# A change to a kernel

A Trainium2 kernel in raw Bass. Each change is traced through the code before it is run; then its result is given, and at the end why.

## The inputs

From the reference program:

~~~python
D_MODEL = 1024
BATCH = 1
SEQ = 512
DEPTH = 1
DEC_BATCH = 8
DEC_SEQ = 8
PAST_LEN = 4096
PAGE_SIZE = 128
M_HEADS = 4
M_DK = D_MODEL // 8
M_DV = D_MODEL // M_HEADS
G_HEADS = 4
G_DK = D_MODEL // 8
G_DV = D_MODEL // G_HEADS
G_RANK = 16
G_TAU = 16.0
D_FF = 2688
CONV_W = 3
PLE_DIM = 256
CHUNK = 64
EPS = 1e-6
MQK_W = M_HEADS * M_DK
MV_W = M_HEADS * M_DV
GK_W = G_HEADS * G_DK
GV_W = G_HEADS * G_DV
IN_SIZES = [MQK_W, MQK_W, MV_W, M_HEADS, M_HEADS, MV_W,
            GK_W, GK_W, GV_W, G_RANK, GV_W,
            D_MODEL, D_MODEL]
N_IN = sum(IN_SIZES)
SPLIT_IDX = [int(v) for v in np.cumsum(IN_SIZES)[:-1]]
kernel_name = "mlstm_gla_gated_hybrid_step"
_drawn_inputs = setup_inputs
def setup_inputs(seed: int = 0) -> dict:
    key = jax.random.key(seed)
    ks = iter(jax.random.split(key, 40))
    def nrm(shape, scale):
        return jax.random.normal(next(ks), shape, jnp.float32) * scale
    def gain(shape):
        return 1.0 + nrm(shape, 0.05)
    d = {}
    d['x_prompt'] = nrm((BATCH, SEQ, D_MODEL), 1.0)
    d['x_sample'] = nrm((DEC_BATCH, DEC_SEQ, D_MODEL), 1.0)
    d['state_mlstm_C'] = nrm((DEPTH, DEC_BATCH, M_HEADS, M_DK, M_DV), 0.05)
    d['state_mlstm_n'] = nrm((DEPTH, DEC_BATCH, M_HEADS, M_DK), 0.5)
    d['state_mlstm_m'] = nrm((DEPTH, DEC_BATCH, M_HEADS), 1.0)
    d['state_gla_S'] = nrm((DEPTH, DEC_BATCH, G_HEADS, G_DK, G_DV), 0.1)
    d['state_ffn_conv'] = nrm((DEPTH, DEC_BATCH, CONV_W - 1, D_FF), 1.0)
    d['p_prompt'] = nrm((DEPTH, BATCH, SEQ, PLE_DIM), 1.0)
    d['p_sample'] = nrm((DEPTH, DEC_BATCH, DEC_SEQ, PLE_DIM), 1.0)
    d['norm_mix_g'] = gain((DEPTH, D_MODEL))
    d['w_in'] = nrm((DEPTH, D_MODEL, N_IN), D_MODEL ** -0.5)
    d['b_mi'] = nrm((DEPTH, M_HEADS), 0.1)
    d['b_mf'] = jnp.linspace(3.0, 6.0, M_HEADS, dtype=jnp.float32)[None, :] + nrm((DEPTH, M_HEADS), 0.1)
    d['g_mnorm'] = gain((DEPTH, MV_W))
    d['w_lr2'] = nrm((DEPTH, G_RANK, GK_W), G_RANK ** -0.5)
    d['b_lr2'] = nrm((DEPTH, GK_W), 0.1)
    d['g_gnorm'] = gain((DEPTH, GV_W))
    d['w_pa'] = nrm((DEPTH, MV_W, D_MODEL), MV_W ** -0.5)
    d['w_pb'] = nrm((DEPTH, GV_W, D_MODEL), GV_W ** -0.5)
    d['w_o'] = nrm((DEPTH, D_MODEL, D_MODEL), 0.5 * D_MODEL ** -0.5)
    d['norm_ffn_g'] = gain((DEPTH, D_MODEL))
    d['w_up'] = nrm((DEPTH, D_MODEL, 2 * D_FF), D_MODEL ** -0.5)
    d['conv_w'] = nrm((DEPTH, CONV_W, D_FF), CONV_W ** -0.5)
    d['conv_b'] = nrm((DEPTH, D_FF), 0.02)
    d['w_down'] = nrm((DEPTH, D_FF, D_MODEL), 0.5 * D_FF ** -0.5)
    d['norm_ple_g'] = gain((DEPTH, D_MODEL))
    d['w_ple_gate'] = nrm((DEPTH, D_MODEL, D_MODEL), D_MODEL ** -0.5)
    d['w_ple_proj'] = nrm((DEPTH, PLE_DIM, D_MODEL), 0.5 * PLE_DIM ** -0.5)
    d['final_norm_g'] = gain((D_MODEL,))
    return d
def setup_inputs(seed=0):
    import zlib
    import numpy as np
    out = dict(_drawn_inputs(seed))
    spreads = {}
    factors = {'g_mnorm': 7.476, 'g_gnorm': 6.989, 'conv_b': 8.0, 'norm_ple_g': 133.857}
    for name, (base, spread) in spreads.items():
        noise = np.random.default_rng([zlib.crc32(name.encode()), seed]).standard_normal(out[name].shape)
        drawn = base * np.exp(spread * noise) if base else spread * noise
        out[name] = __import__('jax').numpy.asarray(drawn.astype(out[name].dtype))
    for name, factor in factors.items():
        out[name] = (out[name] * factor).astype(out[name].dtype)
    return out
~~~

## The kernel

This version passes the check below. Parts that the changes do not touch are left out, as marked.

~~~python
from contextlib import ExitStack
import numpy as np
import concourse.bass as bass
from concourse import mybir
F32 = mybir.dt.float32
F32R = mybir.dt.float32r
I8 = mybir.dt.int8
ALU = mybir.AluOpType
ACT = mybir.ActivationFunctionType
P = 128
D = 1024
KT = D // P
TP, NB, LS = 512, 8, 8
TS = NB * LS
T = TP + TS
HALF = T // 2
H = 4
DK, DV = 128, 256
L = 128
NC = TP // L
FF = 2688
FT = FF // P
PLE = 256
PK = PLE // P
RANK = 16
TAU = 16.0
EPS = 1e-6
NY_POOL = 3
NGT = 4
V_BY_VECTOR = {"mv": (1, 3), "gv": (0, 1, 3)}
UW = 2048
NORM_MIX, NORM_M, NORM_G, NORM_FFN, NORM_PLE, NORM_OUT = range(6)
PROMPT_LEVELS = [64, 32, 16, 8, 4, 2, 1]
SAMPLE_LEVELS = [4, 2, 1]
ZMO, ZGG, ZGA, ZGB = 0, 8, 16, 24
def chunk_span(c):
    return (c * L, L) if c < NC else (TP, TS)
def plan():
    units = [("misc", 0)]
    units += [("mq", i) for i in range(2)] + [("mk", i) for i in range(2)] + [("mv", i) for i in range(4)]
    units += [("gq", i) for i in range(2)] + [("gk", i) for i in range(2)] + [("gv", i) for i in range(4)]
    units += [(n, i) for n in ("mo", "gg", "ga", "gb") for i in range(4)]
    units += [(n, i) for n in ("pa", "pb", "wo") for i in range(4)]
    units += [("up", i) for i in range(FT)] + [("down", i) for i in range(2 * KT)]
    units += [("pproj", 0)] + [("pgate", i) for i in range(6)]
    at = {x: n for n, x in enumerate(units)}
    sched = [("norm_in",)]
    def unit(kind, i, after=None, before=()):
        u = at[(kind, i)]
        sched.append(("unit", u))
        sched.extend(before)
        for n in range(2 if kind == "pgate" else len(tiles_of(kind, i))):
            sched.append(("tile", u, n))
            sched.extend((after or {}).get(n, ()))
    def units_of(kind, n, after):
        for i in range(n):
            unit(kind, i, {0: after.get(2 * i, ()), 1: after.get(2 * i + 1, ())})
# ... lines 58 to 78 left out
        kind, i = ("mo", 2 * c) if c < 2 else ("gg", 2 * c - 4)
        unit(kind, i, {n: units_of_gate[n] for n in range(2)})
        unit(kind, i + 1, {n: units_of_gate[2 + n] for n in range(2)})
    units_of("ga", 4, {0: [("gkt", NC), ("lev", NC, 0), ("lpre", NC, 1), ("sload", 2)],
                       1: [("lev", NC, 1), ("tnorm", "m", NC)],
                       2: [("hpre", "g", 0), ("tnorm", "g", NC - 1)],
                       3: [("hout", "g", 0), ("hk", "g", 0, 0)], 4: [("hk", "g", 0, 1)],
                       5: [("hk", "g", 0, 2), ("bt", "m", 0)], 6: [("hk", "g", 0, 3)],
                       7: [("sload", 3), ("hpre", "g", 1), ("bt", "m", 1)]})
    units_of("gb", 4, {0: [("hout", "g", 1), ("hk", "g", 1, 0)], 1: [("hk", "g", 1, 1), ("bt", "m", 2)],
                       2: [("hk", "g", 1, 2), ("tnorm", "g", NC)], 3: [("hk", "g", 1, 3), ("bt", "m", 3)],
                       4: [("bt", "m", 4), ("bt", "m", 5)], 5: [("bt", "m", 6)], 6: [("bt", "m", 7)],
                       7: [("bt", "g", 0)]})
    units_of("pa", 4, {n: [("bt", "g", n + 1)] for n in range(7)})
    units_of("pb", 4, {})
    units_of("wo", 4, {})
    for i in range(FT):
        unit("up", i, before=(("rsum", 1), ("rspread", 1)) if i == 0 else ())
    for i in range(2 * KT):
        unit("down", i)
    unit("pproj", 0, {KT - 2: [("rsum", 2)]}, )
    out = {10: [("rsum", 3)], 12: [("rspread", 3)] + [("yout", n) for n in range(3)],
           13: [("yout", n) for n in range(3, 6)], 14: [("yout", 6), ("yout", 7)]}
    for i in range(4):
        unit("pgate", i, {n: out.get(2 * i + n, ()) for n in range(2)}, before=(("rspread", 2),) if i == 0 else ())
    for i in (2, 3):
        for n in (2, 3):
            g = 2 * i + n + 2
            sched.append(("tile", at[("pgate", i)], n))
            sched.extend(out.get(g, ()))
        if i == 2:
            sched.append(("split", at[("pgate", 4)]))
    for i in (4, 5):
        unit("pgate", i, {n: out.get(2 * i + 4 + n, ()) for n in range(2)})
    sched += [("rsum", 4), ("rspread", 4)]
    return units, sched
MID = {("misc", 0, 0): {KT: ("rsum", 0)}, ("mq", 0, 0): {5: ("rspread", 0)},
       ("up", 0, 0): {KT - 1: ("rsum", 1)}, ("up", 0, 1): {4: ("rspread", 1)},
       ("pgate", 0, 0): {KT: ("rspread", 2)}}
SPANS = [(2 * L, T), (0, 2 * L)]
PLE_ORDER = [(0, n) for n in range(KT)] + [(1, (n + 4) % KT) for n in range(KT)]
def chunks_of(n):
    return {3: (2, 3, 4), 4: (0, 1)}.get(n, tuple(range(NC + 1)))
def levels_of(c, g):
    return (PROMPT_LEVELS if c < NC else SAMPLE_LEVELS)[2 * g:2 * g + 2]
def tiles_of(kind, i):
    if kind == "misc":
        return [("misc", 0)]
    if kind in ("mv", "gv"):
        return [(kind, (i, c)) for c in range(NC + 1)]
    if kind == "up":
        return [("gate", i), ("val", i)]
    if kind == "down":
        return [("down", i // 2)] if i % 2 else []
    if kind == "pproj":
        return [("pproj", n) for n in range(KT)]
    if kind == "pgate":
        return [("pgate", g) for g in {0: (0, 1), 1: (2, 3), 2: (4, 5, 8, 9), 3: (6, 7, 10, 11),
                                       4: (12, 13), 5: (14, 15)}[i]]
    return [(kind, 2 * i), (kind, 2 * i + 1)]
def aux_jobs(stage):
    if stage[0] in ("rsum", "gkt"):
        return 1 + (stage[0] == "gkt")
    if stage[0] in ("rspread", "bt", "la"):
        return 1 if stage in (("rspread", 3), ("rspread", 4)) else 2
    if stage[0] == "rows":
        return 3 if stage[1] == 3 else 0
    if stage[0] == "m1":
        return 4
    if stage[0] in ("m2", "gout"):
        return 2 * H
    if stage[0] == "lev":
        return len(levels_of(*stage[1:]))
    if stage[0] in ("hout", "hk"):
        return 1 if stage[0] == "hout" else 4
    return 0
def build(nc, ins, outs):
    units, sched = plan()
    tile_at, job_at, nt, nj = {}, {}, 0, 0
    bank_of, use_of, bank0 = [], [], 0
    tiles_until = {}
    for s in sched:
        if s[0] == "unit":
            tile_at[s] = nt
        elif s[0] == "tile":
            tile_at[s] = nt
# ... lines 165 to 173 left out
    zs = nc.dram_tensor("gate_scratch", [32, P, T], F32).ap()
    hs = nc.dram_tensor("residual_scratch", [KT, P, T], F32).ap()
    with ExitStack() as ctx:
        base = 16512
        where = [base]
        def at(name, shape, dt, offset):
            return nc.alloc_sbuf_tensor_at(name, shape, dt, offset=offset)
        def put(name, shape, dt=F32):
            n = int(np.prod(shape[1:])) * (1 if dt == I8 else 4)
            t = at(name, shape, dt, where[0])
            where[0] += (n + 31) // 32 * 32
            return t
        ident = put("ident", [P, P])
        ones = put("ones", [P, P])
# ... lines 188 to 190 left out
        gains = put("gains", [P, 6, KT])
# ... lines 192 to 205 left out
        X = where[0]
# ... lines 207 to 209 left out
        VM = X + 36864
        vm = at("vm", [P, NC + 1, H, DV + 1], F32, VM)
        xT = at("xT", fm, F32, VM)
        VG = VM + 20576
# ... lines 214 to 220 left out
        QM = VG + 20480
# ... lines 222 to 228 left out
        QG = QM + 18432
# ... lines 230 to 233 left out
        ST = QG + 18432
# ... lines 235 to 243 left out
        QB = G0 + 8192
# ... lines 245 to 250 left out
        MK = QB + 6400 + 1056
# ... lines 252 to 255 left out
        SM = MK + 6912
# ... lines 257 to 278 left out
        FS = X + 36864 + 2 * FT * T * 4
        GW = 2 + TP + NB * (2 + LS)
# ... lines 281 to 287 left out
        rsv = at("rsv", [P, T], F32, FS + 16416)
        convout = at("convout", [P, FT, 2 + 2 * NB], F32, FS + 18720)
        sqp = [sq2, af]
        h2 = at("h2", fm, F32, X)
        h3 = at("h3", fm, F32, X + 18432)
# ... lines 293 to 299 left out
        yt = at("yt", fm, F32, X + 36864 * 3 + 4608)
        ps = ctx.enter_context(nc.psum_tensor("ps", [P, 2, 2, 512], F32))
        aux = ctx.enter_context(nc.psum_tensor("aux", [P, 4, 512], F32))
        def sem(name):
            return ctx.enter_context(nc.semaphore(name))
        def sems(name, n):
            return [sem(f"{name}{i}") for i in range(n)]
# ... lines 307 to 312 left out
        aux_ready = sem("aux_ready")
# ... lines 314 to 330 left out
        rs_ready = sem("rs_ready")
# ... lines 332 to 403 left out
        h3_sq = sem("h3_sq")
# ... lines 405 to 407 left out
        y_ready = sem("y_ready")
        y_out = sem("y_out")
        block = ctx.enter_context(nc.Block())
        def two(ap):
            return ap.rearrange("p (a b) -> p a b", a=2)
        def tile(t):
            return ps[:, t % 2, :, 0:HALF]
        def bcast(ap, n, where_):
            shape = list(ap.shape)
            return ap.unsqueeze(where_).broadcast_to(shape[:where_] + [n] + shape[where_:])
        def f32(ap):
            return ap.bitcast(F32)
        def pair_no(which, p):
            return 2 * (which == "g") + p
        ST_LOADED = [16, 80, 96, 160]
        def hm_of(x, k):
            return x[k // 4][:, k % 4, :]
        def half_of(e):
            return slice(TS * e, TS * (e + 1))
# ... lines 427 to 437 left out
        def xl_buffer(c, g, n):
            return (xl01[:, 0], xl01[:, 1], xl2[:, 0], xl3[:, 0])[2 * (g % 2) + n]
        @block.sync
        def _(sp):
            sp.dma_start(gains[:, :, :], ins["gains"]).then_inc(gains_in, 16)
            for u, (kind, i) in enumerate(units):
                s = u % 2
# ... lines 445 to 451 left out
                else:
# ... lines 453 to 469 left out
                    else:
                        sp.dma_start(wraw[:, s, :], ins[src][i % 4 if kind == "pgate" else i, :, :]).then_inc(raw_in[s], 16)
            for g, (a, n) in enumerate(PLE_ORDER[:KT + NY_POOL]):
                sp.wait_ge(yp_ready if a else y_ready, g - a * KT + 1)
                lo, hi = SPANS[a]
                sp.dma_start(outs["yT"][:, n, lo:hi], yt[:, n, lo:hi]).then_inc(y_out, 16)
        NCONST = 12 * 16
        def raw_count(u):
            return 16 * (u // 2 + 1)
        def width(u):
            kind, i = units[u]
            if kind == "misc":
                return KT * P
            if kind == "down":
                return 11 * P if i % 2 == 0 else 10 * P
            return UW
        def used(eng, u):
            kind, i = units[u]
            if kind == "down" and i % 2 == 0:
                eng.wait_ge(half_done, i // 2 + 1)
            else:
                eng.wait_ge(tile_ready, tiles_until[u])
        @block.gpsimd
        def _(pool):
            pool.wait_ge(rs_ready, 5)
            lo, hi = SPANS[1]
            for k, (_, n) in enumerate(PLE_ORDER[KT:KT + NY_POOL]):
                pool.wait_ge(y_pre, k + 1)
                nc.gpsimd.tensor_tensor(yt[:, n, lo:hi], yt[:, n, lo:hi], rsv[:, lo:hi], ALU.mult)\
                    .then_inc(yp_ready, 1)
        @block.tensor
        def _(pe):
            def bank(j):
                if use_of[j] > 1:
                    pe.wait_ge(aux_free[bank_of[j]], use_of[j] - 1)
                return aux[:, bank_of[j], :]
            def slot(t):
                if t >= 2:
                    pe.wait_ge(tile_free[t % 2], t // 2)
            def rsum(n):
                pe.wait_ge(sq_sum, n + 1)
                src, b = acc if n else acc0, bank(job_at[("rsum", n)])
                for c in chunks_of(n):
                    t0, ln = chunk_span(c)
                    mm = nc.tensor.matmul(b[0:ln, c:c + 1], src[:, t0:t0 + ln], ones[:, 0:1], start=True, stop=True)
                mm.then_inc(aux_ready, 1)
            def rspread(n):
                pe.wait_ge(rs_diag, n + 1)
                j, d = job_at[("rspread", n)], vrs if n else sq[:, 1]
                if n >= 3:
                    b, (lo, hi) = bank(j), SPANS[n - 3]
                    full = min(hi, TP)
                    mm = nc.tensor.matmul(b[:, 0:full - lo], ones[:, :], d[:, lo:full], start=True, stop=True)
                    if hi > TP:
                        mm = nc.tensor.matmul(b[:, TP - lo:hi - lo], ones[0:TS, :], d[0:TS, TP:], start=True, stop=True)
                    mm.then_inc(aux_ready, 1)
                    return
                nc.tensor.matmul(bank(j), ones[:, :], d[:, 0:TP], start=True, stop=True).then_inc(aux_ready, 1)
                nc.tensor.matmul(bank(j + 1)[:, 0:TS], ones[0:TS, :], d[0:TS, TP:], start=True, stop=True)\
                    .then_inc(aux_ready, 1)
            def rows_of(x):
                return lambda k: x[:, k, :]
            def mid_stage(s):
                (rsum if s[0] == "rsum" else rspread)(s[1])
            def product(t, blocks, hi, lo, s, start=True, stop=True, ready=None, mid={}, low_part=None):
                for n, (col, k) in enumerate(blocks):
                    if n in mid:
                        mid_stage(mid[n])
                    if ready:
                        for q, before in ready:
                            pe.wait_ge(q, before + k + 1)
                    first, last = start and n == 0, stop and n == len(blocks) - 1
                    wh, wl = whi[:, s, col:col + P], wlo[:, s, col:col + P]
                    for x, w, f, e in ((hi, wh, first, False), (lo, wh, False, False), (hi, wl, False, last)):
                        if w is wl and low_part:
                            continue
                        for a in range(2):
                            mm = nc.tensor.matmul(ps[:, t % 2, a, 0:HALF], w, x(k)[:, a * HALF:(a + 1) * HALF],
# ... lines 548 to 586 left out
            for s in sched:
# ... lines 588 to 646 left out
                elif s[0] == "bt":
# ... lines 648 to 653 left out
                    for c in range(NC):
                        mm = nc.tensor.transpose(b[:, c * L:(c + 1) * L], v[:, c, hd, c0:c0 + P], ident[:, :])
                    mm.then_inc(aux_ready, 1)
                    nc.tensor.transpose(bank(j + 1)[:, 0:TS], v[rows, NC, 2 + hd // 2, c0:c0 + P], ident[rows, rows])\
                        .then_inc(aux_ready, 1)
                elif s[0] == "rsum" and s[1] >= 2:
                    rsum(s[1])
                elif s[0] == "rspread" and s[1] >= 3:
                    rspread(s[1])
                elif s[0] == "rows" and s[1] == 3:
# ... lines 664 to 666 left out
                    for c in range(NC):
                        mm = nc.tensor.transpose(b[:, c * P:(c + 1) * P], rr[:, c * L:(c + 1) * L], ident[:, :])
                    mm.then_inc(aux_ready, 1)
                    b = bank(j + 1)
                    nc.tensor.transpose(b[0:TS, 0:P], rr[:, TP:T], ident[:, :]).then_inc(aux_ready, 1)
                    b = bank(j + 2)
                    n = NC + NB
                    for h in range(H):
                        mm = nc.tensor.matmul(b[:, h * n:(h + 1) * n], sel[:, h, :], rowc[:, 4, :],
                                              start=True, stop=True)
                    mm.then_inc(aux_ready, 1)
                elif s[0] == "m1":
                    c = s[1]
                    t0, ln = chunk_span(c)
                    b = bank(j)
                    for h in range(H):
                        mm = nc.tensor.matmul(b[:, h * ln:(h + 1) * ln], sel[:, h, :], r1[:, t0:t0 + ln],
                                              start=True, stop=True)
                    mm.then_inc(aux_ready, 1)
                    b = bank(j + 1)
                    for h in range(H):
                        mm = nc.tensor.matmul(b[:, h * ln:(h + 1) * ln], sel[:, h, :], ri[:, t0:t0 + ln],
                                              start=True, stop=True)
                    mm.then_inc(aux_ready, 1)
                    if c == 0:
                        pe.wait_ge(fm_ready, 2 * H)
                    b = bank(j + 2)
                    for h in range(H):
                        mm = nc.tensor.transpose(b[0:ln, h * P:(h + 1) * P], mk[:, h, t0:t0 + ln], ident[:, :])
                    mm.then_inc(aux_ready, 1)
                    b = bank(j + 3)
                    for h in range(H):
                        mm = nc.tensor.matmul(b[0:ln, h * ln:(h + 1) * ln], mk[:, h, t0:t0 + ln],
                                              mq[:, h, t0:t0 + ln], start=True, stop=True)
                    mm.then_inc(aux_ready, 1)
                elif s[0] == "m2":
                    c = s[1]
# ... lines 704 to 811 left out
        def _(dve):
            V = nc.vector
            n_step = [0]
            def link(ins):
                n_step[0] += 1
                ins.then_inc(dve_step, 1)
                dve.wait_ge(dve_step, n_step[0])
            def job(j):
                dve.wait_ge(aux_ready, j + 1)
                return aux[:, bank_of[j], :]
            def free(ins, j):
                ins.then_inc(aux_free[bank_of[j]], 1)
# ... lines 824 to 834 left out
            def lo_part(u):
                s, n = u % 2, width(u)
                dve.wait_ge(split_hi, u + 1)
                V.tensor_tensor(wlo[:, s, 0:n], wraw[:, s, 0:n], f32(whi[:, s, 0:n]), ALU.subtract)\
                    .then_inc(split_lo, 1)
            def rsum(n, j):
                ms, y, t = stat[:, 0, :], rscol[:, :] if n == 0 else stat[:, 1, :], stat[:, 2, :]
                b = job(j)
                c0, c1 = chunks_of(n)[0], min(chunks_of(n)[-1] + 1, NC)
                i = V.tensor_scalar(ms[:, c0:c1], b[:, c0:c1], 1.0 / D, EPS, ALU.mult, ALU.add)
                if NC in chunks_of(n):
                    i = V.tensor_scalar(ms[0:TS, NC:], b[0:TS, NC:NC + 1], 1.0 / D, EPS, ALU.mult, ALU.add)
                free(i, j)
                dve.wait_ge(aux_free[bank_of[j]], use_of[j])
                dve.sem_inc(ms_ready, 1)
                dve.wait_ge(ms_root, n + 1)
                link(V.reciprocal(y, y))
                link(V.scalar_tensor_tensor(t, y, -0.5, y, ALU.mult, ALU.mult))
                link(V.tensor_tensor(t, t, ms, ALU.mult))
                link(V.scalar_tensor_tensor(y, t, 1.5, y, ALU.add, ALU.mult))
                if n == 0:
                    dve.wait_ge(ident_in, 16)
                d = vrs if n else sq[:, 1]
                i = V.tensor_tensor(d[:, c0 * P:c1 * P].rearrange("p (c s) -> p c s", s=P),
                                    bcast(ident[:, :], c1 - c0, 1), bcast(y[:, c0:c1], P, 2), ALU.mult)
                if NC in chunks_of(n):
                    i = V.tensor_scalar(d[0:TS, TP:], ident[0:TS, 0:TS], y[0:TS, NC:NC + 1], None, ALU.mult)
                i.then_inc(rs_diag, 1)
            def rspread(n, j):
                out = rsv if n else rs
                if n >= 3:
                    lo, hi = SPANS[n - 3]
                    free(V.tensor_copy(out[:, lo:hi], job(j)[:, 0:hi - lo]), j)
                    dve.wait_ge(aux_free[bank_of[j]], use_of[j])
                    dve.sem_inc(rs_ready, 1)
                    return
                free(V.tensor_copy(out[:, 0:TP], job(j)), j)
                i = V.tensor_copy(out[:, TP:], job(j + 1)[:, 0:TS])
                free(i, j + 1)
                for a in range(2):
                    dve.wait_ge(aux_free[bank_of[j + a]], use_of[j + a])
                dve.sem_inc(rs_ready, 1)
            def split_lo_of(dst, src, hi, done):
                V.tensor_tensor(dst, src, f32(hi), ALU.subtract).then_inc(done, 1)
            def add_square(n, x):
                if n == 0:
                    link(V.tensor_tensor(acc[:, :], x, x, ALU.mult))
                else:
                    link(V.tensor_tensor(sq2[:, :], x, x, ALU.mult))
                    i = V.tensor_tensor(acc[:, :], acc[:, :], sq2[:, :], ALU.add)
                    if n == KT - 1:
                        i.then_inc(sq_sum, 1)
                    else:
                        link(i)
            def evac(kind, i, t):
# ... lines 890 to 906 left out
                elif kind in ("mo", "gg", "ga", "gb"):
                    k = ng["stg"]
                    ng["stg"] += 1
                    if k >= 2:
                        dve.wait_ge(stg_out[k % 2], 16 * (k // 2))
                    V.tensor_tensor(two(stg[:, k % 2, :]), full, two(rs[:, :]), ALU.mult).then_inc(fr, 1)
                elif kind == "pa":
                    g = gt_take()
                    V.tensor_tensor(two(merged[:, i, :]), full, two(gt[:, g % NGT, :]), ALU.mult).then_inc(fr, 1)
                    dve.wait_ge(fr, t // 2 + 1)
                    dve.sem_inc(gt_used, 1)
                elif kind == "pb":
# ... lines 919 to 921 left out
                    g = gt_take()
                    V.tensor_tensor(two(gt[:, g % NGT, :]), full, two(gt[:, g % NGT, :]), ALU.mult).then_inc(fr, 1)
                    dve.wait_ge(fr, t // 2 + 1)
                    link(V.tensor_tensor(merged[:, i, :], merged[:, i, :], gt[:, g % NGT, :], ALU.add))
# ... lines 926 to 929 left out
                elif kind == "wo":
# ... lines 931 to 933 left out
                    x = hst[:, i % 2, :]
                    V.tensor_tensor(two(x), full, two(xr[:, i % 2, :]), ALU.add).then_inc(fr, 1)
                    dve.wait_ge(fr, t // 2 + 1)
                    dve.sem_inc(h_pre, 1)
# ... lines 938 to 941 left out
                elif kind == "gate":
# ... lines 943 to 952 left out
                    V.tensor_tensor(tail[:, :, 2:], p1[:, n1:HALF].rearrange("p (b s) -> p b s", s=LS),
                                    rsv[:, TP:].rearrange("p (b s) -> p b s", s=LS), ALU.mult).then_inc(fr, 1)
                    dve.wait_ge(fr, t // 2 + 1)
                    dve.sem_inc(ff_g, 1)
# ... lines 957 to 962 left out
                elif kind == "val":
                    V.tensor_tensor(two(vrs[:, :]), full, two(rsv[:, :]), ALU.mult).then_inc(fr, 1)
                    dve.wait_ge(ff_sg, i + 1)
                    link(V.tensor_tensor(cv[:, 2:], cv[:, 2:], sg[:, 2:], ALU.mult))
# ... lines 967 to 974 left out
                elif kind == "down":
# ... lines 976 to 980 left out
                    x = h2[:, i, :]
                    V.tensor_tensor(two(x), full, two(x), ALU.add).then_inc(fr, 1)
                    dve.wait_ge(fr, t // 2 + 1)
                    dve.sem_inc(h2_new, 1)
                    add_square(i, x)
                elif kind == "pproj":
                    V.tensor_copy(two(pj[:, i, :]), full).then_inc(fr, 1)
                    dve.wait_ge(fr, t // 2 + 1)
                    dve.wait_ge(e_hi, i + 1)
                    V.scalar_tensor_tensor(elo[:, i, :], h2[:, i, :], gains[:, NORM_PLE, i:i + 1],
                                           f32(ehi[:, i, :]), ALU.mult, ALU.subtract).then_inc(e_lo, 1)
                elif kind == "pgate":
                    g, (lo, hi) = i, SPANS[PLE_ORDER[i][0]]
                    if g >= 2:
                        dve.wait_ge(h3_new, g - 1)
                    V.tensor_tensor(sgp[:, g % 2, 0:hi - lo], ps[:, t % 2, 0, 0:hi - lo], rsv[:, lo:hi], ALU.mult)\
                        .then_inc(fr, 1)
                    dve.wait_ge(fr, t // 2 + 1)
                    dve.sem_inc(pg_pre, 1)
                    if g >= 1:
                        merge_ple(g - 1)
                    if g >= 2:
                        sum_square(g - 2)
                    if g == 2 * KT - 1:
                        merge_ple(g)
                        sum_square(g - 1)
                        sum_square(g)
            def merge_ple(g):
                n, (lo, hi) = PLE_ORDER[g][1], SPANS[g // KT]
                x = sgp[:, g % 2, 0:hi - lo]
                dve.wait_ge(pg_sig, g + 1)
                link(V.tensor_tensor(x, x, pj[:, n, lo:hi], ALU.mult))
                V.tensor_tensor(h3[:, n, lo:hi], x, h2[:, n, lo:hi], ALU.add).then_inc(h3_new, 1)
            def sum_square(g):
                n, (lo, hi) = g % KT, SPANS[g // KT]
                dve.wait_ge(h3_sq, g + 1)
                x = sqp[g % 2][:, lo:hi]
                if n == 0:
                    i = V.tensor_copy(acc[:, lo:hi], x)
                else:
                    i = V.tensor_tensor(acc[:, lo:hi], acc[:, lo:hi], x, ALU.add)
                if n == KT - 1:
                    i.then_inc(sq_sum, 1)
                else:
                    i.then_inc(sq_used, 1)
                    dve.wait_ge(sq_used, g - g // KT + 1)
            def gt_take():
                k = ng["gt"]
                ng["gt"] += 1
                dve.wait_ge(gt_sig, k + 1)
                return k
            def tnorm(which, c):
                n = ng["tn"]
                ng["tn"] += 1
                hn = H if c < NC else 2
                v = (vm if which == "m" else vg)[:, c, H - hn:H, :]
                S = [nsm[:, k, 0:hn] for k in range(6)]
                mean, var = nmv[:, 0:hn, 0], nmv[:, 0:hn, 1]
                dve.wait_ge(h_out, h_out_of[(which, c)])
                for h in range(hn):
                    i = V.bn_stats(nstat[:, h, :], v[:, h, 0:DV])
                link(i)
                for h in range(hn):
                    i = V.bn_aggr(nmv[:, h, :], nstat[:, h, :])
                link(i)
                if which == "m":
                    link(V.scalar_tensor_tensor(S[0], v[:, :, DV], -1.0, v[:, :, DV], ALU.mult, ALU.max))
                    link(V.tensor_tensor(S[0], S[0], colT[:, c, 2, :] if c < NC else colS[:, :], ALU.max))
# ... lines 1049 to 1070 left out
            for s in sched:
# ... lines 1072 to 1092 left out
                        lo_part(u + 1)
                elif s[0] == "split":
                    lo_part(s[1])
                elif s[0] == "tile":
                    kind, i = tiles_of(*units[s[1]])[s[2]]
                    if kind not in ("mv", "gv"):
                        evac(kind, i, t)
                    elif i[1] in V_BY_VECTOR[kind]:
                        h, c = i
                        if kind == "gv" and h == 0:
                            dve.wait_ge(cp_out, 16)
                            dve.wait_ge(aux_ready, job_at[("m1", NC)] + 4)
                        dve.wait_ge(tile_ready, t + 1)
                        dst = vm[:, c, h, 0:DV] if kind == "mv" else vg[:, c, h, :]
                        V.tensor_scalar(dst, ps[:, t % 2, 0, 0:DV], rscol[:, c:c + 1], None, ALU.mult)\
                            .then_inc(tile_free[t % 2], 1)
                        dve.wait_ge(tile_free[t % 2], t // 2 + 1)
                        dve.sem_inc(v_ready, 1)
                elif s[0] == "rsum":
                    rsum(s[1], j)
                elif s[0] == "rspread":
                    rspread(s[1], j)
                    if s[1] == 4:
                        lo, hi = SPANS[1]
                        for _, n in PLE_ORDER[KT + NY_POOL:]:
                            V.scalar_tensor_tensor(yt[:, n, lo:hi], h3[:, n, lo:hi], gains[:, NORM_OUT, n:n + 1],
                                                   rsv[:, lo:hi], ALU.mult, ALU.mult).then_inc(y_ready, 1)
                elif s[0] == "yout":
                    n, (lo, hi) = s[1], SPANS[0]
                    V.scalar_tensor_tensor(yt[:, n, lo:hi], h3[:, n, lo:hi], gains[:, NORM_OUT, n:n + 1],
                                           rsv[:, lo:hi], ALU.mult, ALU.mult).then_inc(y_ready, 1)
                elif s[0] == "rows" and s[1] == 0:
                    dve.wait_ge(const_in, NCONST)
                    R = [x[:, :] for x in rowt]
                    V.tensor_copy(cmask[:, :, :], cmaskf[:, :, :])
                    link(V.memset(rr[:, :], 0.0))
                    V.tensor_scalar(R[ROW_LI], R[ROW_LI], bgate[:, 0:1], None, ALU.add)
                    link(V.tensor_scalar(R[ROW_XF], R[ROW_XF], bgate[:, 1:2], None, ALU.add))
                    V.scalar_tensor_tensor(R[ROW_T], R[ROW_XF], -1.0, R[ROW_XF], ALU.mult, ALU.max)\
                        .then_inc(row_abs, 1)
                elif s[0] == "rows" and s[1] == 1:
                    dve.wait_ge(row_ln, 1)
                    link(V.scalar_tensor_tensor(R[ROW_LF], R[ROW_XF], 0.0, R[ROW_T], ALU.min, ALU.subtract))
                    V.tensor_tensor_scan(R[ROW_B], reset[0:H, :], R[ROW_LF], 0.0, ALU.mult, ALU.add)
                    V.tensor_copy(R[ROW_D0], R[ROW_LF])
                    V.tensor_copy(R[ROW_D1], R[ROW_LI])
                    link(V.tensor_tensor(rowc[:, 0, 0:NB], R[ROW_LF][:, TP:T:LS], m0[:, :], ALU.add))
                    V.memset(R[ROW_D0][:, TP:T:LS], -3.0e38)
                    link(V.tensor_tensor(R[ROW_D1][:, TP:T:LS], rowc[:, 0, 0:NB], R[ROW_LI][:, TP:T:LS], ALU.max))
                    link(V.tensor_tensor_scan(R[ROW_M], R[ROW_D0], R[ROW_D1], 0.0, ALU.add, ALU.max))
                elif s[0] == "rows" and s[1] == 2:
                    V.memset(rowc[:, 1, 0:1], 0.0)
# ... lines 1145 to 1156 left out
                    def spread(dst, row, k):
                        for lo, hi, n, w, c0 in ((0, TP, NC, L, 0), (TP, T, NB, LS, NC)):
                            V.tensor_tensor(dst[:, lo:hi].rearrange("p (c s) -> p c s", s=w),
                                            row[:, lo:hi].rearrange("p (c s) -> p c s", s=w),
                                            bcast(rowc[:, k, c0:c0 + n], w, 2), ALU.add)
# ... lines 1162 to 1166 left out
                elif s[0] == "rows":
# ... lines 1168 to 1178 left out
                    free(V.tensor_copy(carry[:, :, :].rearrange("p h c -> p (h c)"), b[:, 0:H * (NC + NB)]), j + 2)
                    dve.wait_ge(aux_free[bank_of[j + 2]], use_of[j + 2])
                elif s[0] == "m1":
                    c = s[1]
                    t0, ln = chunk_span(c)
                    def hv(x, n=ln):
                        return x.rearrange("p (h s) -> p h s", h=H)
# ... lines 1186 to 1190 left out
                    free(i, j)
                    dve.wait_ge(aux_free[bank_of[j]], use_of[j])
                    dve.sem_inc(p_pre, 1)
                    b = job(j + 1)
                    i = V.tensor_tensor(qt[:, :, 0:ln], mq[:, :, t0:t0 + ln], hv(b[:, 0:H * ln]), ALU.mult)
                    free(i, j + 1)
                    dve.wait_ge(aux_free[bank_of[j + 1]], use_of[j + 1])
                    dve.sem_inc(qt_ready, 1)
                    b = job(j + 2)
# ... lines 1200 to 1205 left out
                    free(i, j + 2)
                    dve.wait_ge(aux_free[bank_of[j + 2]], use_of[j + 2])
                    dve.sem_inc(kt_ready, 1)
                    b = job(j + 3)
# ... lines 1210 to 1216 left out
                    free(i, j + 3)
                    dve.wait_ge(aux_free[bank_of[j + 3]], use_of[j + 3])
                    dve.sem_inc(at_ready, 1)
                elif s[0] == "m2":
                    c = s[1]
                    for h in range(H):
# ... lines 1223 to 1229 left out
                        free(i, j + h)
                        dve.wait_ge(aux_free[bank_of[j + h]], use_of[j + h])
                        dve.sem_inc(c_ready, 1)
                    if c == NC - 1:
                        V.tensor_copy(nout[:, :, NB], cst[:, 0, :, DV]).then_inc(c_ready, 1)
                elif s[0] == "la":
                    h = s[1]
                    for a in range(2):
# ... lines 1238 to 1240 left out
                        free(i, j + a)
                    dve.wait_ge(aux_free[bank_of[j + 1]], use_of[j + 1])
                    V.scalar_tensor_tensor(stg[:, h % 2, :], cum[:, h, :], -1.0, cum[:, h, :], ALU.mult, ALU.max)\
                        .then_inc(la_abs, 1)
# ... lines 1245 to 1251 left out
                elif s[0] == "gpre":
# ... lines 1253 to 1255 left out
                    cc = cum[:, :, t0:t0 + ln]
                    dve.wait_ge(aux_ready, j)
                    if c == 0:
                        dve.wait_ge(cum_ready, H)
# ... lines 1260 to 1322 left out
                        def late(x):
                            return x.rearrange("p h (b s) -> p h b s", s=2 * w)[:, :, :, w:]
# ... lines 1325 to 1422 left out
        def _(act):
            A = nc.scalar
            n_step = [0]
            def link(ins):
                n_step[0] += 1
                ins.then_inc(act_step, 1)
                act.wait_ge(act_step, n_step[0])
            def hi_part(u):
                s, n = u % 2, width(u)
                act.wait_ge(raw_in[s], raw_count(u))
                if u >= 2:
                    used(act, u - 2)
                A.activation(whi[:, s, 0:n], wraw[:, s, 0:n], ACT.Copy).then_inc(split_hi, 1)
            def root(src, dst, done):
                A.activation(dst, src, ACT.Sqrt).then_inc(done, 1)
            gate_use = []
            for s in sched:
# ... lines 1440 to 1445 left out
            def gate_load():
                k = ng["gl"]
                if k >= len(gate_use):
                    return
                ng["gl"] += 1
                if k >= NGT:
                    act.wait_ge(gt_used, k - NGT + 1)
                z = gate_use[k][0]
                act.wait_ge(stg_out[z % 2], 16 * (z // 2 + 1))
                act.dma_start(gt[:, k % NGT, :], zs[z, :, :]).then_inc(gt_in[k % NGT], 16)
            def gate_sigmoid():
                k = ng["gt"]
                ng["gt"] += 1
                act.wait_ge(gt_in[k % NGT], 16 * (k // NGT + 1))
                silu = gate_use[k][1]
                if silu:
                    m = sum(x[1] for x in gate_use[:k])
                    if m:
                        act.wait_ge(silu_used, m)
                A.activation(sgt[:, :] if silu else gt[:, k % NGT, :], gt[:, k % NGT, :], ACT.Sigmoid).then_inc(gt_sig, 1)
            def square(g):
                n, (lo, hi) = PLE_ORDER[g][1], SPANS[g // KT]
                act.wait_ge(h3_new, g + 1)
                if g >= 2:
# ... lines 1470 to 1472 left out
                    else:
                        act.wait_ge(sq_used, m - m // KT + 1)
                A.activation(sqp[g % 2][:, lo:hi], h3[:, n, lo:hi], ACT.Square).then_inc(h3_sq, 1)
                if 0 <= g - KT < NY_POOL:
                    A.activation(yt[:, n, lo:hi], h3[:, n, lo:hi], ACT.Copy,
                                 scale=gains[:, NORM_OUT, n:n + 1]).then_inc(y_pre, 1)
            def state_load(q):
                if q == 2:
                    act.wait_ge(st_out[0], 16 * 8)
                    act.wait_ge(cp_out, 32)
                src = ins["C_in"] if q < 2 else ins["S_in"]
                for e in range(2):
                    act.dma_start(st[e][:, :, 0:DV], src[2 * (q % 2) + e, :, :, :]).then_inc(st_in[e], 16)
            def state_reload(q, i):
                src = ins["C_in"] if q < 2 else ins["S_in"]
                for e in range(2):
                    act.wait_ge(st_out[e], 16 * (4 * (q - 1) + i + 1))
                    act.dma_start(st[e][:, i:NB:4, 0:DV], src[2 * (q % 2) + e, :, i:NB:4, :]).then_inc(st_in[e], 16)
            def copy_out(j, dst, src_p, wd):
                act.wait_ge(aux_ready, j + 1)
                i = A.activation(dst, aux[0:src_p, bank_of[j], 0:wd], ACT.Copy)
                i.then_inc(aux_free[bank_of[j]], 1)
                act.wait_ge(aux_free[bank_of[j]], use_of[j])
                act.sem_inc(h_out, 1)
            for n in range(4):
                act.dma_start(xT[:, 2 * n:2 * n + 2, :], ins["xT"][:, 2 * n:2 * n + 2, :]).then_inc(x_in[n], 16)
            act.wait_ge(gains_in, 16)
            for s in sched:
# ... lines 1501 to 1519 left out
                elif s[0] == "tile":
                    kind, i = tiles_of(*units[s[1]])[s[2]]
                    tt = t
                    if kind in ("mv", "gv"):
# ... lines 1524 to 1533 left out
                        if kind == "gv" and h == 0 and c == 2:
                            act.wait_ge(cp_out, 16)
                            act.wait_ge(aux_ready, job_at[("m1", NC)] + 4)
                        if kind == "mv" and h == 1 and c == 0:
                            state_load(0)
# ... lines 1539 to 1550 left out
                    elif kind in ("pa", "pb"):
                        gate_sigmoid()
                        if kind == "pb":
                            act.wait_ge(mg_pre, i + 1)
                            A.activation(mghi[:, i, :], merged[:, i, :], ACT.Copy).then_inc(mg_hi, 1)
                        if kind == "pb" and i == KT - 1:
                            act.wait_ge(mg_lo, KT)
# ... lines 1558 to 1560 left out
                    elif kind == "wo":
# ... lines 1562 to 1565 left out
                        A.activation(ahi[:, i, :], hst[:, i % 2, :], ACT.Copy,
                                     scale=gains[:, NORM_FFN, i:i + 1]).then_inc(c_hi, 1)
                    elif kind == "gate":
                        act.wait_ge(ff_g, 2 * i + 1)
                        A.activation(convout[:, i, 0:2], gbuf[:, TP:TP + 2], ACT.Copy)
                        A.activation(convout[:, i, 2:].rearrange("p (b s) -> p b s", s=2),
                                     gbuf[:, 2 + TP:].rearrange("p (b s) -> p b s", s=2 + LS)[:, :, LS:],
                                     ACT.Copy).then_inc(ff_g, 1)
                        act.wait_ge(ff_cv, i + 1)
                        A.activation(sg[:, 2:], cv[:, 2:], ACT.Sigmoid).then_inc(ff_sg, 1)
                    elif kind == "val":
                        act.wait_ge(ff_pre, i + 1)
                        if i == 0:
                            act.wait_ge(hs_out[0], 16 * KT // 2)
                            act.wait_ge(hs_out[1], 16 * KT // 2)
                        A.activation(achi[:, i, :], af[:, :], ACT.Copy).then_inc(ff_hi, 1)
                        if i == FT - 1:
                            act.wait_ge(tile_ready, tt + 1)
# ... lines 1584 to 1587 left out
                    elif kind == "down" and i == 0:
                        act.wait_ge(p_in, 16)
                        A.activation(phi[:, :, :], praw[:, :, :], ACT.Copy).then_inc(p_hi, PK)
                    elif kind == "pproj":
                        if i == 0:
                            act.wait_ge(h2_new, KT)
                        A.activation(ehi[:, i, :], h2[:, i, :], ACT.Copy,
                                     scale=gains[:, NORM_PLE, i:i + 1]).then_inc(e_hi, 1)
                    elif kind == "pgate":
                        g, (lo, hi) = i, SPANS[PLE_ORDER[i][0]]
                        act.wait_ge(pg_pre, g + 1)
                        x = sgp[:, g % 2, 0:hi - lo]
                        A.activation(x, x, ACT.Sigmoid).then_inc(pg_sig, 1)
                        for k in [g - 1] * (g >= 1) + [g] * (g == 2 * KT - 1):
                            square(k)
                elif s[0] == "rsum":
                    n = s[1]
                    act.wait_ge(ms_ready, n + 1)
                    root(stat[:, 0, :], rscol[:, :] if n == 0 else stat[:, 1, :], ms_root)
                elif s == ("rspread", 4):
                    lo, hi = SPANS[1]
                    for k, (_, n) in enumerate(PLE_ORDER[KT + NY_POOL:]):
                        act.wait_ge(y_ready, KT + k + 1)
                        act.dma_start(outs["yT"][:, n, lo:hi], yt[:, n, lo:hi]).then_inc(y_out, 16)
                elif s == ("rows", 0):
                    act.wait_ge(row_abs, 1)
                    x = rowt[ROW_T][:, :]
                    link(A.activation(x, x, ACT.Exp, scale=-1.0))
                    A.activation(x, x, ACT.Ln, bias=1.0).then_inc(row_ln, 1)
                elif s == ("rows", 2):
                    act.wait_ge(row_pre, 1)
                    x = rowt[ROW_T][:, :]
                    A.activation(ri[:, :], ri[:, :], ACT.Exp)
                    A.activation(rr[32:32 + H, :], x, ACT.Exp)
                    A.activation(rr[64:64 + H, :], rowt[ROW_M][:, :], ACT.Exp, scale=-1.0)
                    A.activation(rowc[:, 4, :], rowc[:, 4, :], ACT.Exp).then_inc(row_exp, 4)
                    act.dma_start(outs["m"], mout[:, :]).then_inc(out_done, 16)
                elif s[0] == "m1":
                    c = s[1]
                    t0, ln = chunk_span(c)
                    act.wait_ge(p_pre, c + 1)
                    A.activation(pw[0:ln, :, 0:ln], pw[0:ln, :, 0:ln], ACT.Exp).then_inc(p_exp, 1)
                elif s[0] == "m2":
# ... lines 1631 to 1667 left out
                elif s[0] == "gpre":
# ... lines 1669 to 1672 left out
                    A.activation(kf[:, :, 0:ln], kf[:, :, 0:ln], ACT.Exp, scale=1 / TAU).then_inc(kd_exp, 1)
                    A.activation(pw[:, :, 0:ln], cum[:, :, t0:t0 + ln], ACT.Exp, scale=1 / TAU).then_inc(eb_ready, 1)
                elif s[0] == "lpre":
                    c, g = s[1:]
# ... lines 1677 to 1712 left out
def pack(w, width):
    k, n = w.shape
    v = w.reshape(k // P, P, n // width, width).transpose(2, 1, 0, 3)
    return np.ascontiguousarray(v).reshape(n // width, P, k // P * width)
def vec(g):
    return np.ascontiguousarray(g.reshape(-1, P).T)
# ... lines 1719 to 1733 left out
def kernel(x_prompt, x_sample, state_mlstm_C, state_mlstm_n, state_mlstm_m, state_gla_S,
# ... lines 1735 to 1740 left out
    def tokens(p, s):
        x = np.concatenate([a(p).reshape(TP, -1), a(s).reshape(TS, -1)], axis=0)
        return np.ascontiguousarray(x.T.reshape(-1, P, T).transpose(1, 0, 2))
# ... lines 1744 to 1751 left out
    for at, n, lo in ((0, H, 0), (32, H, H), (64, RANK, 2 * H)):
# ... lines 1753 to 1761 left out
        gains=np.ascontiguousarray(np.stack([vec(a(g).reshape(-1)) for g in (
            norm_mix_g, g_mnorm, g_gnorm, norm_ffn_g, norm_ple_g, final_norm_g)], axis=1)),
# ... lines 1764 to 1774 left out
    ins = {n: nc.dram_tensor(f"in_{n}", x.shape, mybir.dt.from_np(x.dtype), kind="ExternalInput").ap()
# ... lines 1776 to 1778 left out
    outs = {n: nc.dram_tensor(f"out_{n}", s, F32, kind="ExternalOutput").ap() for n, s in shapes.items()}
# ... lines 1780 to 1793 left out
~~~

## The check

Each version is built for the chip and then run in the instruction-level simulator with its race detector on. The run must end, and the outputs must be finite and agree with the reference within bounds. A version can fail by a data race, a semaphore race, a deadlock, NaN or inf, wrong values, a read of memory that it has not written, or a refusal by the build. The simulator fills memory that was never written with NaN and refuses most reads of bytes that still belong to an earlier tile.

## Change 1, to the kernel above

~~~diff
--- before.py
+++ after.py
@@ -27,6 +27,7 @@
 EPS = 1e-6
 NY_POOL = 3
 NGT = 4
+IDLE_PRODUCTS = 7
 V_BY_VECTOR = {"mv": (1, 3), "gv": (0, 1, 3)}
 UW = 2048
 NORM_MIX, NORM_M, NORM_G, NORM_FFN, NORM_PLE, NORM_OUT = range(6)
@@ -97,8 +98,8 @@
     for i in range(2 * KT):
         unit("down", i)
     unit("pproj", 0, {KT - 2: [("rsum", 2)]}, )
-    out = {10: [("rsum", 3)], 12: [("rspread", 3)] + [("yout", n) for n in range(3)],
-           13: [("yout", n) for n in range(3, 6)], 14: [("yout", 6), ("yout", 7)]}
+    out = {10: [("rsum", 3)], 12: [("rspread", 3), ("yout", 0), ("yout", 1)], 13: [("yout", 2)],
+           15: [("yout", n) for n in range(3, 5)]}
     for i in range(4):
         unit("pgate", i, {n: out.get(2 * i + n, ()) for n in range(2)}, before=(("rspread", 2),) if i == 0 else ())
     for i in (2, 3):
@@ -507,11 +508,19 @@
                 if t >= 2:
                     pe.wait_ge(tile_free[t % 2], t // 2)
             def rsum(n):
+                if n == 4:
+                    for _ in range(IDLE_PRODUCTS):
+                        nc.tensor.matmul(ps[:, 0, 1, 0:P], ones[:, :], ones[:, :], start=True, stop=True)
                 pe.wait_ge(sq_sum, n + 1)
                 src, b = acc if n else acc0, bank(job_at[("rsum", n)])
                 for c in chunks_of(n):
                     t0, ln = chunk_span(c)
-                    mm = nc.tensor.matmul(b[0:ln, c:c + 1], src[:, t0:t0 + ln], ones[:, 0:1], start=True, stop=True)
+                    mm = nc.tensor.matmul(b[0:ln, c:c + 1], src[:, t0:t0 + ln], ones[:, 0:1], start=True, stop=n < 4)
+                    if n == 4:
+                        if c == 0:
+                            pe.wait_ge(h3_sq, 2 * KT)
+                        mm = nc.tensor.matmul(b[0:ln, c:c + 1], sqp[(2 * KT - 1) % 2][:, t0:t0 + ln], ones[:, 0:1],
+                                              start=False, stop=True)
                 mm.then_inc(aux_ready, 1)
             def rspread(n):
                 pe.wait_ge(rs_diag, n + 1)
@@ -1004,7 +1013,6 @@
                     if g == 2 * KT - 1:
                         merge_ple(g)
                         sum_square(g - 1)
-                        sum_square(g)
             def merge_ple(g):
                 n, (lo, hi) = PLE_ORDER[g][1], SPANS[g // KT]
                 x = sgp[:, g % 2, 0:hi - lo]
@@ -1019,11 +1027,15 @@
                     i = V.tensor_copy(acc[:, lo:hi], x)
                 else:
                     i = V.tensor_tensor(acc[:, lo:hi], acc[:, lo:hi], x, ALU.add)
-                if n == KT - 1:
+                if g in (KT - 1, 2 * KT - 2):
                     i.then_inc(sq_sum, 1)
                 else:
                     i.then_inc(sq_used, 1)
                     dve.wait_ge(sq_used, g - g // KT + 1)
+            def yout(n):
+                lo, hi = SPANS[0]
+                V.scalar_tensor_tensor(yt[:, n, lo:hi], h3[:, n, lo:hi], gains[:, NORM_OUT, n:n + 1],
+                                       rsv[:, lo:hi], ALU.mult, ALU.mult).then_inc(y_ready, 1)
             def gt_take():
                 k = ng["gt"]
                 ng["gt"] += 1
@@ -1111,16 +1123,17 @@
                 elif s[0] == "rsum":
                     rsum(s[1], j)
                 elif s[0] == "rspread":
-                    rspread(s[1], j)
                     if s[1] == 4:
-                        lo, hi = SPANS[1]
+                        for n in range(5, KT):
+                            yout(n)
+                        b, (lo, hi) = job(j), SPANS[1]
                         for _, n in PLE_ORDER[KT + NY_POOL:]:
                             V.scalar_tensor_tensor(yt[:, n, lo:hi], h3[:, n, lo:hi], gains[:, NORM_OUT, n:n + 1],
-                                                   rsv[:, lo:hi], ALU.mult, ALU.mult).then_inc(y_ready, 1)
+                                                   b[:, 0:hi - lo], ALU.mult, ALU.mult).then_inc(y_ready, 1)
+                    else:
+                        rspread(s[1], j)
                 elif s[0] == "yout":
-                    n, (lo, hi) = s[1], SPANS[0]
-                    V.scalar_tensor_tensor(yt[:, n, lo:hi], h3[:, n, lo:hi], gains[:, NORM_OUT, n:n + 1],
-                                           rsv[:, lo:hi], ALU.mult, ALU.mult).then_inc(y_ready, 1)
+                    yout(s[1])
                 elif s[0] == "rows" and s[1] == 0:
                     dve.wait_ge(const_in, NCONST)
                     R = [x[:, :] for x in rowt]
@@ -1606,6 +1619,8 @@
                     root(stat[:, 0, :], rscol[:, :] if n == 0 else stat[:, 1, :], ms_root)
                 elif s == ("rspread", 4):
                     lo, hi = SPANS[1]
+                    act.wait_ge(aux_ready, j + 1)
+                    A.activation(rsv[:, lo:hi], aux[:, bank_of[j], 0:hi - lo], ACT.Copy).then_inc(rs_ready, 1)
                     for k, (_, n) in enumerate(PLE_ORDER[KT + NY_POOL:]):
                         act.wait_ge(y_ready, KT + k + 1)
                         act.dma_start(outs["yT"][:, n, lo:hi], yt[:, n, lo:hi]).then_inc(y_out, 16)
~~~

### Trace

1. The diff, hunk by hunk.
 - `IDLE_PRODUCTS = 7`: a new constant, used only in the PE `rsum`.
 - `out`: `yout` stages 3 and 4 move to key 15, and stages 5..7 leave the schedule.
 - PE `rsum`, n == 4: seven products go into `ps[:, 0, 1, 0:P]`. Per chunk, a second product reads `sqp[1]` and accumulates into the same aux column, after a wait on `h3_sq`.
 - `evac` for pgate: `sum_square(g)` is dropped for g = 15.
 - `sum_square`: `sq_sum` is incremented at g = 7 and g = 14.
 - `yout(n)`: a new helper holding the old yout instruction.
 - DVE `("rspread", 4)`: `yout(5..7)` come first, then five outputs read the aux bank in PSUM directly. The copy to `rsv`, the `aux_free` increment and the `rs_ready` increment go.
 - ACT `("rspread", 4)`: a copy from the aux bank to `rsv[:, 0:256]` increments `rs_ready`.

2. Key 15 in `out`: is it ever looked up? For units 4 and 5 the key is `2 * i + 4 + n`: i = 4 gives 12, 13 and i = 5 gives 14, 15. Key 10 comes from `g = 2 * i + n + 2` with i = 3, n = 2. DVE therefore runs yout 0, 1 after tile 12, yout 2 after 13, yout 3, 4 after 15, then 5, 6, 7 in the rspread stage. The order is 0..7, each increments `y_ready` once, and the sync queue waits `g + 1` for g = 0..7 in that order. Closed.

3. Idle products: can they overwrite a tile still being read? The target is half 1 of slot 0. `ps` is `[P, 2, 2, 512]` F32, so each half is one 2 KiB bank. The pgate evacuation reads `ps[:, t % 2, 0, 0:hi - lo]`, which is half 0, at most 320 columns. The last visible reader of half 1 is the pproj `tensor_copy(..., full)`, which increments `tile_free`; later pgate tiles in slot 0 pass `pe.wait_ge(tile_free[t % 2], t // 2)` before the idle products. A pgate read still in flight is in a different bank. `span_product` is left out, but the evacuation reads only half 0. `ones` has been a matmul operand since the first `rsum`. Nobody reads the idle results.

4. `sq_sum` and the accumulator. Stages 0, 1, 2 account for three increments, g = 7 makes 4, g = 14 makes 5, and PE waits `n + 1` = 5. At that point `acc[:, 0:256]` holds the squares of g = 8..14, seven terms. The eighth, g = 15, is in `sqp[15 % 2]` = `sqp[1]`, columns 0:256, and PE reads `sqp[(2 * KT - 1) % 2]`, also index 1. The sum is complete.

5. `sq_used` after the change: do the waits still match? DVE increments at g = 0..6 (7 values) and g = 8..13 (values 8..13). The own wait at g = 13 is 13 - 1 + 1 = 13, met. ACT `square(15)` uses the wait on `sq_used`; if m is g - 2 = 13, it asks for 13, met. The line defining m is left out, but the count through g = 13 is unchanged by the diff. `square(9)` is the one reusing the buffer of g = 7, whose `sq_sum` increment is unchanged. No wait needs the fourteenth increment among the printed lines.

6. `h3_sq` on PE: `pe.wait_ge(h3_sq, 2 * KT)` asks for 16. Sixteen squares each increment once, and at g = 15 ACT runs `square(14)` and `square(15)`. DVE issues merge 14, sum 13, merge 15, sum 14, so `h3_new` reaches 16 without depending on PE. There is no cycle. The wait stands between the two products of chunk 0 and covers chunk 1 too.

7. Accumulation in the aux bank. Chunk 0: start on column 0, then `start=False` adds to it. Chunk 1: start clears the bank's written bits, then column 1 is written and added to. Column 0 is already finished, and the Trainium skill's PSUM page says such a start clears bits, not data. For n < 4, `stop=n < 4` stays True. The increment is on the last product of chunk 1.

8. Removed `sum_square(15)` also held DVE's wait on `h3_sq` 16. Is `h3[:, 3, 0:256]`, written by merge 15, ordered before DVE reads it in the last outputs? `square(15)` waits `h3_new` 16, PE waits `h3_sq` 16, and `rsum(4)` on DVE waits on PE's `aux_ready`. The order survives through that chain.

9. DVE operands: in `scalar_tensor_tensor`, in0 is `h3` in SBUF, the scalar is `gains`, and in1 is `b` in PSUM. That is one PSUM tensor input, which is legal. `b[:, 0:256]` is written by one product with `full` = 256. The output lies in SBUF.

10. `rsv[:, 0:256]` is now written by ACT. Former readers are DVE's pgate evacuations for g = 8..15; each waits for its own `fr` before `pg_pre`, and ACT has waited `pg_pre` 16. Youts read columns 256:576, which are disjoint. GpSimd waits `rs_ready` 5: four from DVE and one from ACT's copy on completion. ACT's increment follows `aux_ready`, which follows `rs_diag` 5, which DVE issues after its fourth increment. No earlier threshold can be met by the wrong increment.

11. The dropped `aux_free` increment: `("rsum", 4), ("rspread", 4)` are the final stages, so no later job calls `bank(j)` for it. In the ACT branch `j` is set on a line not printed; `copy_out(j, ...)` has the same need.

12. Do `yt` writes made later touch what PE now reads? `yt` starts at X + 115200 and takes 8 * 576 * 4 = 18432 bytes, ending at X + 133632. `FS` is X + 36864 + 96768 = X + 133632. `yt` stops exactly where the FS buffers begin. Where `af` lies is not printed, but it was already written by squares while youts ran.

13. The aux bank of `("rspread", 4)` is read by DVE (five times) and by ACT (once), both after `aux_ready` j + 1. Does anything order the two readers? Nothing does; both may start at once on one bank. The Trainium skill's PSUM page warns that on silicon VectorE and ScalarE reading one bank and quadrant together raise a collision, reads included. As memory accesses they are two reads of stable data, so neither can change what the other sees. PE writes nothing there afterwards. Whether the simulator's detector counts two reads as a bank conflict is not settled by the code.

14. Weighing. Counts, accumulation, orders and operands close. The one open hazard is the concurrent read in step 13: a hazard on the chip, while a race detector ordinarily needs a write in the pair. The riskiest new access otherwise is PE's read of `sqp[1]`, closed by `pe.wait_ge(h3_sq, 2 * KT)`. The forecast is a pass, with a bank conflict as the likeliest failure.

Verdict before the run: it passes the check (chance of passing: 62 in 100).

### Result

The version failed with a data race.

~~~text
PsumBankConflict: PSUM bank conflict (core 0): Activation READ(aux) and the earlier DVE READ(aux) both use PSUM bank 4, partitions 0-31, and nothing orders them: the earlier instruction is DVE instruction #1412 and engine Activation is only synchronized with DVE instructions through #1404.
Prior Instruction I-13232 : DVE TensorScalarPtr out=[dt.float32@yt_156_set+1728:[[4608, 128], [1, 256]]] in=[dt.float32@h3_148_set+1728:[[4608, 128], [1, 256]], dt.float32@gains_54_set+43:[[48, 128], [1, 1]], dt.float32@aux_set:[[2048, 128], [1, 256]]] op0=AluOpType.mult reverse0=False op1=AluOpType.mult reverse1=False apply_transpose=False is_tensor_scalar_addr=False is_scalar_tensor_tensor=True is_tensor_tensor_scan=False negate_second_output=False  update:S[y_ready]++1
Current Instruction I-14604 : ACT Activation wait:S[aux_ready]>=249 out=[dt.float32@rsv_145_set:[[576, 128], [1, 256]]] in=[dt.float32@aux_set:[[2048, 128], [1, 256]], 0, 1, 0] func=ActivationFunctionType.Copy  update:S[rs_ready]++1
  Fi
~~~

## Trying a fix

Step 13 found it: the `("rspread", 4)` bank has two unordered readers. Offset `yt+1728` is 3 * 576, so DVE #1412 is the fifth direct output; Activation I-14604 is the new `rsv` copy, waiting only for `aux_ready` 249. The repair tried here orders them. The message is cut after "Fi".

~~~diff
--- before.py
+++ after.py
@@ -1128,4 +1128,5 @@
                             yout(n)
                         b, (lo, hi) = job(j), SPANS[1]
+                        dve.wait_ge(rs_ready, 5)
                         for _, n in PLE_ORDER[KT + NY_POOL:]:
                             V.scalar_tensor_tensor(yt[:, n, lo:hi], h3[:, n, lo:hi], gains[:, NORM_OUT, n:n + 1],
~~~

ACT's copy supplies the fifth `rs_ready` on completion, after four from DVE, so all five direct reads follow it. The copy needs only `aux_ready`; its waits on `y_ready` come later, so no cycle forms. `yout(5..7)` stay ahead of the wait, and GpSimd still gets its `rsv`. The remaining risk is a second fault that the run had not reached, such as a value or count resting on left-out lines; that weighs little. Chance of passing: 90 in 100.

The patched version passed the check.

The pass confirms that `dve.wait_ge(rs_ready, 5)` orders the two readers; the patched version was not run on a chip. It cures the fault and keeps the direct reads from PSUM. It gives up the overlap of ACT's copy with DVE's five outputs. ACT could instead wait for `y_ready` 13 before its copy, which would hold back GpSimd's products until those outputs were done.

## Why change 1 failed

The rule that decides the case is on the Trainium skill's PSUM page: two engines may not access one bank and quadrant at the same time, reads included. Before the change only DVE read the bank in the `("rspread", 4)` stage: `rspread` copied it to `rsv`, and the outputs read SBUF. A chip is exposed too: that page measured overlapping ScalarE and VectorE reads as `PSUM_COLLISION`, mostly with wrong data. Whether these two would overlap in time is not shown, but nothing prevented it.

The trace in hindsight. Step 13 found the exact pair and wrote that nothing orders the two readers, then set it aside because "they are two reads of stable data, so neither can change what the other sees". That is false for PSUM: the page that the step itself cites says that colliding reads mostly return wrong data. Step 14 then assumed that "a race detector ordinarily needs a write in the pair", though the rule is stated per bank and quadrant, reads included. The waits `job(j)` on DVE and `act.wait_ge(aux_ready, j + 1)` on ACT already showed two unordered engines on one bank, enough to forecast a failure.

The deciding counts of steps 4, 6, 10 and 12 hold on recount: 5 for `sq_sum`, 16 for `h3_sq`, 5 for `rs_ready`, and `yt` ending at X + 133632. Step 5's 13 increments of `sq_used` hold too; what ACT asks for rests on a left-out line.

To carry over. When a change makes a second engine read a PSUM bank directly, find the semaphore that orders the two engines on that bank and quadrant; two reads of finished data need that order just as a read and a write do.
